# A change to a kernel

A Trainium2 kernel in Tile. Each change is traced through the code before it is run; then its result is given, and at the end why.

## The inputs

From the reference program:

~~~python
D_MODEL = 1024
BATCH = 1
SEQ = 512
DEPTH = 2
CHUNK = 64
Q_BLOCK = 128
N_MIXERS = 2
N_RET_LAYERS = (DEPTH + 1) // 2
N_DIFF_LAYERS = DEPTH // 2
MIX_WIDTH = D_MODEL
MEM_LEN = 256
MEM_HEADS = 4
MEM_HEAD_DIM = 64
MEM_WIDTH = MEM_HEADS * MEM_HEAD_DIM
MAIN_WIDTH = MIX_WIDTH - MEM_WIDTH
RET_HEADS = 6
RET_V_DIM = MAIN_WIDTH // RET_HEADS
RET_QK_DIM = RET_V_DIM // 2
DIFF_HEADS = 6
DIFF_HEAD_DIM = MAIN_WIDTH // (2 * DIFF_HEADS)
DIFF_V_DIM = 2 * DIFF_HEAD_DIM
IN_WIDTH = 3 * MAIN_WIDTH + MEM_WIDTH
FFN_DIM = -(-8 * D_MODEL // (3 * 256)) * 256
EPS = 1e-6
kernel_name = 'hybrid_retention_diffattn_block'
_drawn_inputs = setup_inputs
def setup_inputs(seed: int = 0) -> dict:
    key = jax.random.key(seed)
    ks = jax.random.split(key, 24)
    n = jax.random.normal
    f = jnp.float32
    def gain(k, shape):
        return 1.0 + 0.02 * n(k, shape, f)
    return {
        'x': n(ks[0], (BATCH, SEQ, D_MODEL), f),
        'mem': n(ks[1], (BATCH, MEM_LEN, D_MODEL), f),
        'attn_norm_w': gain(ks[2], (DEPTH, D_MODEL)),
        'w_in': n(ks[3], (DEPTH, D_MODEL, IN_WIDTH), f) * D_MODEL ** -0.5,
        'w_out': n(ks[4], (DEPTH, MIX_WIDTH, D_MODEL), f) * MIX_WIDTH ** -0.5,
        'mem_norm_w': gain(ks[5], (D_MODEL,)),
        'w_mem_kv': n(ks[6], (DEPTH, D_MODEL, 2 * MEM_WIDTH), f) * D_MODEL ** -0.5,
        'mem_q_norm_w': gain(ks[7], (DEPTH, MEM_HEAD_DIM)),
        'mem_k_norm_w': gain(ks[8], (DEPTH, MEM_HEAD_DIM)),
        'ret_gn_w': gain(ks[9], (N_RET_LAYERS, RET_HEADS, RET_V_DIM)),
        'diff_q_norm_w': gain(ks[10], (N_DIFF_LAYERS, DIFF_HEAD_DIM)),
        'diff_k_norm_w': gain(ks[11], (N_DIFF_LAYERS, DIFF_HEAD_DIM)),
        'diff_lambda_q1': 0.1 * n(ks[12], (N_DIFF_LAYERS, DIFF_HEAD_DIM), f),
        'diff_lambda_k1': 0.1 * n(ks[13], (N_DIFF_LAYERS, DIFF_HEAD_DIM), f),
        'diff_lambda_q2': 0.1 * n(ks[14], (N_DIFF_LAYERS, DIFF_HEAD_DIM), f),
        'diff_lambda_k2': 0.1 * n(ks[15], (N_DIFF_LAYERS, DIFF_HEAD_DIM), f),
        'diff_subln_w': gain(ks[16], (N_DIFF_LAYERS, DIFF_V_DIM)),
        'ffn_norm_w': gain(ks[17], (DEPTH, D_MODEL)),
        'w_gate_up': n(ks[18], (DEPTH, D_MODEL, 2 * FFN_DIM), f) * D_MODEL ** -0.5,
        'w_down': n(ks[19], (DEPTH, FFN_DIM, D_MODEL), f) * FFN_DIM ** -0.5,
    }
def setup_inputs(seed=0):
    import zlib
    import numpy as np
    out = dict(_drawn_inputs(seed))
    spreads = {}
    factors = {'mem_norm_w': 8.0,
     'mem_q_norm_w': 8.0,
     'mem_k_norm_w': 8.0,
     'ret_gn_w': 4.634,
     'diff_q_norm_w': 5.833,
     'diff_k_norm_w': 6.27,
     'diff_lambda_q2': 200.0,
     'diff_subln_w': 109.597,
     'ffn_norm_w': 2.803,
     'diff_lambda_q1': 2.959}
    for name, (base, spread) in spreads.items():
        noise = np.random.default_rng([zlib.crc32(name.encode()), seed]).standard_normal(out[name].shape)
        drawn = base * np.exp(spread * noise) if base else spread * noise
        out[name] = __import__('jax').numpy.asarray(drawn.astype(out[name].dtype))
    for name, factor in factors.items():
        out[name] = (out[name] * factor).astype(out[name].dtype)
    return out
~~~

## The kernel

This version passes the check below. Parts that the changes do not touch are left out, as marked.

~~~python
import heapq
import math
from contextlib import ExitStack
import numpy as np
import concourse.bass as bass
import concourse.tile as tile
from concourse import mybir
from concourse._compat import with_exitstack
from concourse.masks import make_identity
F32 = mybir.dt.float32
F32R = mybir.dt.float32r
AF = mybir.ActivationFunctionType
ALU = mybir.AluOpType
AX = mybir.AxisListType
P = 128
D = 1024
T = 512
M = 256
KT = D // P
TT = T // P
DEPTH = 2
H = 6
HM = 4
DH = 64
MAIN = 768
FFN = 2816
NF = FFN // P
EPS = 1e-6
LAM_INIT = 0.8 - 0.6 * math.exp(-0.3)
SUBS = ((0, 8), (8, 16), (16, 22))
CW = 1024
C_ATT, C_FFN, C_MEM = 0, 16, 32
C_MQ, C_MK, C_GN, C_DQ, C_DK, C_SUB, C_LAM = 40, 42, 44, 50, 51, 52, 53
NPAR = C_LAM + 4 * DH
def in_blocks(layer):
    r = lambda a, n: list(range(a, a + n))
    if layer == 0:
        out = [("v1", r(1280, 256) + r(2304, 256)), ("v0", r(768, 512))]
        for p in range(3):
            out += [(f"q{p}", r(p * P, P)), (f"k{p}", r(384 + p * P, P))]
        out += [(f"g{h}", r(1536 + h * P, P)) for h in range(H)]
    else:
        q0, q1, q2 = [(f"qk{p}", r(p * 256, 256) + r(768 + p * 256, 256)) for p in range(3)]
        v0, v1, qc = ("v0", r(1536, 512)), ("v1", r(2048, 256)), ("qc", r(2304, 256))
        out = [q0, v0, qc, q1, q2, v1]
    return out
KV_AT = (2, 0)
def chunk_specs():
    specs = []
    r = lambda a, n: list(range(a, a + n))
    for l in range(DEPTH):
        for j, (name, cols) in enumerate(in_blocks(l)):
            if j == KV_AT[l]:
                for i in range(4):
                    specs.append((("kv", l, i), "w_mem_kv", l, i * 256, 2, r(0, 512)))
            n = len(cols) // P
            for i in range(n):
                specs.append((("in", l, name, i), "w_in", l, i * (D // n), KT // n, cols))
        for d in range(KT):
            specs.append((("out", l, d), "w_out", l, 0, KT, r(d * P, P)))
        for s, (f0, f1) in enumerate(SUBS):
            for f in range(f0, f1):
                for u in range(2):
                    specs.append((("gu", l, f, u), "w_gate_up", l, 0, KT, r(u * FFN + f * P, P)))
            for d in range(KT):
                specs.append((("down", l, s, d), "w_down", l, f0 * P, f1 - f0, r(d * P, P)))
    return specs
SPECS = chunk_specs()
INDEX = {s[0]: i for i, s in enumerate(SPECS)}
DELAY = {("pe", "act"): 0.20, ("pe", "dve"): 0.20, ("act", "pe"): 0.23, ("act", "dve"): 0.14,
         ("act", "pool"): 0.17, ("dve", "pe"): 0.20, ("dve", "act"): 0.13, ("dve", "pool"): 0.16,
         ("pool", "pe"): 0.20, ("pool", "dve"): 0.06, ("pool", "act"): 0.08}
EARLY = 0.3
def region(ap):
    step = ap.ap[0][0]
    lo = ap.offset % step
    return ap.tensor.name, lo, lo + 1 + sum(s * (n - 1) for s, n in ap.ap[1:])
def free_size(ap):
    n = 1
    for d in ap.shape[1:]:
        n *= d
    return n
class Weave:
    def __init__(self):
        self.n, self.q = 0, []
        self.clock = {"pe": 0.0, "dve": 0.0, "act": 0.0, "pool": 0.0, "dma": 0.0}
        self.written = {}
        self.floor = self.last = self.cur = 0.0
    @property
    def t(self):
        return self.clock["pe"]
    def add(self, gen, delay=0.0):
        heapq.heappush(self.q, (self.t + delay, self.n, gen))
        self.n += 1
    def run(self, engine, us, outs, ins):
        start = max(self.clock[engine], self.floor)
        for ap in ins + outs:
            name, lo, hi = region(ap)
            for a, b, end, by in self.written.get(name, ()):
                if a < hi and lo < b and by != engine:
                    start = max(start, end + DELAY.get((by, engine), 0.0))
        end = self.clock[engine] = start + us
        for ap in outs:
            name, lo, hi = region(ap)
            w = [z for z in self.written.get(name, ()) if z[0] < lo or z[1] > hi]
            self.written[name] = w + [(lo, hi, end, engine)]
        self.last = end
        self.cur = max(self.cur, end + 0.2)
    def backlog(self):
        return max(self.clock["dve"], self.clock["act"]) - self.t
    def step(self):
        due, _, gen = heapq.heappop(self.q)
        self.clock["pe"] = max(self.t, due - EARLY)
        self.cur = 0.0
        try:
            delay = next(gen)
        except StopIteration:
            return
        due = max(self.t, self.cur) if delay is None else self.t + delay
        heapq.heappush(self.q, (due, self.n, gen))
        self.n += 1
    def pump(self):
        while self.q and self.q[0][0] <= self.t + EARLY:
            self.step()
    def until(self, cond):
        for _ in range(100000):
            if cond():
                return
            self.step()
        raise RuntimeError("the side streams wait for each other")
class Engine:
    def __init__(self, weave, name, engine):
        self.weave, self.name, self.engine = weave, name, engine
    def __getattr__(self, op):
        call = getattr(self.engine, op)
        def go(out, *args, **kw):
            named = [v for k, v in kw.items() if isinstance(v, bass.AP) and k != "accum_out"]
            ins = [v for v in args if isinstance(v, bass.AP)] + named
            outs = [out] + [v for k, v in kw.items() if k == "accum_out"]
            n = free_size(ins[0] if op == "tensor_reduce" else out)
            if self.name == "pe":
                us = max(0.107, n * 0.000417) * (1 if ins[0].dtype == F32R or op == "transpose" else 4)
            elif self.name == "act":
                us = 0.09 + 0.00084 * n + 0.19 * ("accum_out" in kw)
            elif self.name == "pool":
                us = 0.3 + 0.165 * n if kw.get("op") == ALU.pow else 0.17 + 0.0021 * n
            elif self.name == "dma":
                us = n * P * 4 / 360e3
            else:
                us = 0.07 + 0.00104 * n + 0.06 * any(free_size(v) == 1 and n > 1 for v in ins[1:])
            self.weave.run(self.name, us, outs, ins)
            return call(out, *args, **kw)
        return go
@with_exitstack
def body(ctx: ExitStack, tc: tile.TileContext, x_d, mem_d, w_d, par_d, dec_d, ali_d, out_d):
    nc = tc.nc
    const = ctx.enter_context(tc.tile_pool(name="const", bufs=1))
    sb = ctx.enter_context(tc.tile_pool(name="sb", bufs=1))
    ps = ctx.enter_context(tc.tile_pool(name="ps", bufs=1, space=bass.MemoryType.PSUM))
    W = Weave()
    V, A, G = Engine(W, "dve", nc.vector), Engine(W, "act", nc.scalar), Engine(W, "pool", nc.gpsimd)
    TE, DMA = Engine(W, "pe", nc.tensor), Engine(W, "dma", nc.sync)
    uid = [0]
    def nm(s):
        uid[0] += 1
        return f"{s}_{uid[0]}"
    def page(tag, shape, bufs, dt=F32):
        return sb.tile(shape, dt, tag=tag, name=nm(tag), bufs=bufs)
    CAP = {"wk": 12, "qk": 16, "zo": 6, "tab": 3, "ps": 8, "acc": 4, "o": 2}
    free = dict(CAP)
    banks = [0.0] * CAP["ps"]
    def need(tag, n, also=None):
        W.until(lambda: free[tag] >= n and (also is None or free[also] >= n))
        for z in (tag, also) if also else (tag,):
            free[z] -= n
    def take(**tags):
        while any(free[tag] < n for tag, n in tags.items()):
            yield 0.5
        for tag, n in tags.items():
            free[tag] -= n
    def give(tag, n):
        free[tag] += n
        if tag == "ps":
            for _ in range(n):
                heapq.heappush(banks, W.last)
    def wk(shape, dt=F32):
        return page("wk", shape, CAP["wk"] + 1, dt)
    def qk(shape, dt=F32R):
        return page("qk", shape, CAP["qk"], dt)
    def zo(shape, dt=F32):
        return page("zo", shape, CAP["zo"], dt)
    def tab(shape):
        return page("tab", shape, 3)
    def small(n):
        return page("sm", [P, n], 24)
    def bank():
        b = ps.tile([P, 512], F32, tag="ps", name=nm("ps"), bufs=CAP["ps"])
        W.written[region(b[:, :])[0]] = [(0, 512, heapq.heappop(banks), "dve")]
        return b
    def acc():
        need("ps", 1, "acc")
        return bank()
    def f(ap):
        return ap.bitcast(F32)
    ident = const.tile([P, P], F32, name="ident")
    make_identity(nc, ident)
    ones = const.tile([P, P], F32, name="ones")
    nc.vector.memset(ones, 1.0)
    mhalf = const.tile([P, 16], F32, name="mhalf")
    nc.vector.memset(mhalf, -0.5)
    mvH = const.tile([P, 2, HM, P], F32R, name="mvH")
    mvL = const.tile([P, 2, HM, P], F32R, name="mvL")
    nc.gpsimd.memset(f(mvH), 0.0)
    nc.gpsimd.memset(f(mvL), 0.0)
    mkH = const.tile([P, 2, M], F32R, name="mkH")
    mkL = const.tile([P, 2, M], F32R, name="mkL")
    xT = [const.tile([P, T], F32, name=f"xT{k}") for k in range(KT)]
    par = const.tile([P, NPAR], F32, name="par")
    der = const.tile([P, 8], F32, name="der")
    def col(c):
        return par[:, c:c + 1]
    def mm3(out, a, b, start, stop):
        (aH, aL), (bH, bL) = a, b
        TE.matmul(out, lhsT=aH, rhs=bH, start=start, stop=False)
        TE.matmul(out, lhsT=aH, rhs=bL, start=False, stop=False)
        TE.matmul(out, lhsT=aL, rhs=bH, start=False, stop=stop)
    def transpose(out, src):
        TE.transpose(out, src, ident)
    def split_h(dH, src, scale=None):
        if scale is None:
            A.activation(dH, src, AF.Copy)
        else:
            A.activation(dH, src, AF.Copy, scale=scale)
    def split_l(dH, dL, src, scale=None):
        if scale is None:
            V.tensor_tensor(dL, src, f(dH), op=ALU.subtract)
        else:
            V.scalar_tensor_tensor(dL, src, scale, f(dH), op0=ALU.mult, op1=ALU.subtract)
    def split(dH, dL, src, scale=None):
        split_h(dH, src, scale)
        split_l(dH, dL, src, scale)
    def split_later(*parts):
        for dH, _, *src in parts:
            split_h(dH, *src)
        yield
        for p in parts:
            split_l(*p)
    def power(dst, src, n):
        G.tensor_tensor(dst, src, mhalf[:, :n], op=ALU.pow)
    loaded, staged = {}, {}
    def stage_load(i):
        if i in loaded or i >= len(SPECS):
            return
        n = SPECS[i][4] * len(SPECS[i][5])
        raw = page("wr", [P, CW], 3)
        parts = 2 if i < 4 else 1
        cuts = [slice(j * n // parts, (j + 1) * n // parts) for j in range(parts)]
        for s in cuts:
            DMA.dma_start(raw[:, s], w_d[i][:, s])
        loaded[i] = raw, cuts, n
    def stage(i):
        if i in staged or i >= len(SPECS):
            return
        stage_load(i)
        raw, cuts, n = loaded[i]
        W.floor = W.t
        wH = page("wh", [P, CW], 3, F32R)
        wL = page("wl", [P, CW], 3, F32R)
        for s in cuts:
            split_h(wH[:, s], raw[:, s])
            if SPECS[i][0][0] == "in" and SPECS[i][0][1] == 1:
                G.tensor_tensor(wL[:, s], raw[:, s], f(wH[:, s]), op=ALU.subtract)
            else:
                split_l(wH[:, s], wL[:, s], raw[:, s])
        W.floor = 0.0
        staged[i] = [t[:, :n].rearrange("p (k n) -> p k n", k=SPECS[i][4]) for t in (wH, wL)]
    def chunk(*key):
        i = INDEX[key]
        for j in range(3 if i > 3 else 1):
            stage(i + j)
        return staged.pop(i)
    def xw_page():
        return page("xw", [P, T], 2 * KT, F32R)
    def add_square(sq_sum, s, first):
        if first:
            A.activation(sq_sum, s, AF.Square)
        else:
            sq = tab([P, T])[:, :sq_sum.shape[1]]
            A.activation(sq, s, AF.Square)
            G.tensor_tensor(sq_sum, sq_sum, sq, op=ALU.add)
    def sum_squares(srcs, ntok):
        sq_sum = tab([P, T])[:, :ntok]
        for k, s in enumerate(srcs):
            add_square(sq_sum, s, k == 0)
        return sq_sum
    class Norm:
        pass
    def token_norm(srcs, ntok, out, bc=False, sq_sum=None):
        n = ntok // P
        if sq_sum is None:
            sq_sum = sum_squares(srcs, ntok)
        yield
        yield from take(ps=1)
        pr = bank()
        for t in range(n):
            TE.matmul(pr[:, t:t + 1], lhsT=sq_sum[:, t * P:(t + 1) * P], rhs=ones[:, 0:1], start=True, stop=True)
        m, e, r = [page("r", [P, TT], 8)[:, :n] for _ in range(3)]
        V.tensor_scalar(m, pr[:, :n], 1.0 / D, EPS, op0=ALU.mult, op1=ALU.add)
        V.tensor_scalar(e, m, EPS, None, op0=ALU.mult)
        power(r, m, n)
        give("ps", 1)
        out.m, out.em, out.r = m, e, r
        if bc:
            yield from take(wk=1)
            diag = wk([P, T])
            for t in range(TT):
                V.tensor_scalar(diag[:, t * P:(t + 1) * P], ident, r[:, t:t + 1], None, op0=ALU.mult)
            yield
            give("wk", 1)
            yield from take(ps=1)
            pb = bank()
            TE.matmul(pb, lhsT=ones, rhs=diag, start=True, stop=True)
            out.bc = tab([P, T])
            A.activation(out.bc, pb, AF.Copy)
            give("ps", 1)
    def norm_x(c, bc=False):
        xw = []
        for k in range(KT):
            h_, l_ = xw_page(), xw_page()
            split(h_, l_, xT[k], scale=col(c + k))
            xw.append((h_, l_))
        nrm = Norm()
        W.add(token_norm(xT, T, nrm, bc))
        W.pump()
        return xw, nrm
    def first_norm(c, nrm):
        xw, sq_sum = [], tab([P, T])
        def before(i):
            for k in (2 * i, 2 * i + 1):
                h_, l_ = xw_page(), xw_page()
                split(h_, l_, xT[k], scale=col(c + k))
                xw.append((h_, l_))
            for k in (2 * i, 2 * i + 1):
                add_square(sq_sum, xT[k], k == 0)
            if i == 3:
                W.add(token_norm(None, T, nrm, sq_sum=sq_sum))
        return xw, before
    def tok_block(layer, name, xw, evac, before=lambda i: None):
        accs = []
        for i in range(4):
            before(i)
            wH, wL = chunk("in", layer, name, i)
            for t in range(TT):
                ts = slice(t * P, (t + 1) * P)
                if i == 0:
                    accs.append(acc())
                for kk in range(2):
                    k = 2 * i + kk
                    mm3(accs[t], (xw[k][0][:, ts], xw[k][1][:, ts]), (wH[:, kk, :], wL[:, kk, :]), k == 0, k == KT - 1)
                if i == 3:
                    evac(t, accs[t])
                W.pump()
    def tok_block_half(layer, name, xw, evac):
        ws = [chunk("in", layer, name, i) for i in range(2)]
        for t in range(TT):
            a = acc()
            ts = slice(t * P, (t + 1) * P)
            for k in range(KT):
                w = ws[k // 4]
                mm3(a[:, :256], (xw[k][0][:, ts], xw[k][1][:, ts]), (w[0][:, k % 4, :], w[1][:, k % 4, :]), k == 0, k == KT - 1)
                if k == KT - 1:
                    evac(t, a[:, :256])
                if k % 4 == 3:
                    W.pump()
    def feat_tile(a, w, acts, first=True, last=True):
        for i, (k, act) in enumerate(acts):
            mm3(a, (w[0][:, k, :], w[1][:, k, :]), act, first and i == 0, last and i == len(acts) - 1)
            W.pump()
    def group_norm(src, em, groups, dst):
        n = groups * DH
        sq = wk([P, n])
        A.activation(sq, src, AF.Square)
        ms = small(groups)
        V.tensor_reduce(ms, sq.rearrange("p (g d) -> p g d", d=DH), axis=AX.X, op=ALU.add)
        mt, q = small(groups), small(groups)
        V.tensor_scalar(mt, ms, 1.0 / DH, em, op0=ALU.mult, op1=ALU.add)
        power(q, mt, groups)
        yield
        V.tensor_tensor(dst.rearrange("p (g d) -> p g d", d=DH), src.rearrange("p (g d) -> p g d", d=DH),
                                q.unsqueeze(2).to_broadcast([P, groups, DH]), op=ALU.mult)
    def head_norm(z, po, em):
        sq = wk([P, TT, P])
        A.activation(sq, po.rearrange("p (t e) -> p t e", t=TT), AF.Square)
        ms, mt, q = small(TT), small(TT), small(TT)
        V.tensor_reduce(ms, sq, axis=AX.X, op=ALU.add)
        V.scalar_tensor_tensor(mt, ms, 1.0 / P, em, op0=ALU.mult, op1=ALU.add)
        power(q, mt, TT)
        yield
        V.tensor_tensor(z, po.rearrange("p (t e) -> p t e", t=TT), q.unsqueeze(2).to_broadcast([P, TT, P]), op=ALU.mult)
    def mem_load(layer):
        if layer == 0:
            free["qk"] -= 8
            hs, ls = [[qk([P, 2, M]) for _ in range(4)] for _ in range(2)]
        else:
            hs, ls = [[page("v", [P, 3, M], 8, F32R) for _ in range(3)] for _ in range(2)]
        raws = [zo([P, 2, M]) for _ in range(4)]
        n = 2 if layer == 0 else 3
        wm = [(hs[k // n][:, k % n, :], ls[k // n][:, k % n, :]) for k in range(KT)]
        srcs = [raws[k // 2][:, k % 2, :] for k in range(KT)]
        def load(kp):
            DMA.dma_start(raws[kp], mem_d[kp])
        def prepare(kp):
            for k in (2 * kp, 2 * kp + 1):
                split(*wm[k], srcs[k], scale=col(C_MEM + k))
        return wm, srcs, load, prepare
    def mem_kv(layer, mem, before=lambda i: None):
        wm, srcs, load, prepare = mem
        need("ps", 2, "o")
        accs = [bank() for _ in range(2)]
        for i in range(4):
            before(i)
            wH, wL = chunk("kv", layer, i)
            for m in range(2):
                ms = slice(m * P, (m + 1) * P)
# ... lines 425 to 428 left out
        if layer == 0:
            give("qk", 8)
        mem_norm = Norm()
        W.add(mem_side(layer, accs, srcs, mem_norm), 1.0)
        return mem_norm
    def mem_side(layer, accs, srcs, nrm):
        for m in range(2):
            for par_ in range(2):
                src = accs[m][:, 256:512].rearrange("p (a b d) -> p a b d", a=2, b=2)[:, :, par_, :]
                o = slice(par_ * DH, (par_ + 1) * DH)
                dH, dL = [z[:, m].rearrange("p (a b) d -> p a b d", b=2)[:, :, par_, o] for z in (mvH, mvL)]
                split(dH, dL, src)
        yield from token_norm(srcs, M, nrm)
        yield from take(wk=2)
        mkn = []
        for m in range(2):
            mkn.append(wk([P, 256]))
            yield from group_norm(accs[m][:, :256], nrm.em[:, m:m + 1], 4, mkn[m])
        give("ps", 2)
        give("o", 2)
        yield
        for m in range(2):
            yield from take(ps=1)
            pt = bank()
            for hp in range(2):
# ... lines 454 to 458 left out
        give("wk", 2)
        nrm.done = True
    def qc_evac(layer, t, a, nrm, qcs):
        while not hasattr(nrm, "r"):
            yield 1.0
        yield from take(wk=1)
        qn = wk([P, 256])
        yield from group_norm(a, nrm.em[:, t:t + 1], 4, qn)
        give("ps", 1)
        give("acc", 1)
        yield
        yield from take(ps=1)
        pt = bank()
        for hp in range(2):
            transpose(pt[:, hp * P:(hp + 1) * P], qn[:, hp * P:(hp + 1) * P])
        ts = slice(t * P, (t + 1) * P)
        yield from split_later((qcs[0][:, :, ts], qcs[1][:, :, ts], pt[:, :256].rearrange("p (a b) -> p a b", a=2),
                                der[:, layer:layer + 1]))
        give("wk", 1)
        give("ps", 1)
        qcs[2].append(t)
    def qc_pages():
        return page("qc", [P, 2, T], 2, F32R), page("qc", [P, 2, T], 2, F32R), []
    def mem_attention(qcs, mem_norm, opage, done, pages):
        while len(qcs[2]) < TT or not hasattr(mem_norm, "done"):
            yield 1.0
        yield
        for hp in range(2):
            yield from take(ps=1, o=1)
            po = bank()
            for par_ in range(2):
                rows = slice(par_ * DH, (par_ + 1) * DH)
                hm = 2 * hp + par_
                yield from take(wk=6)
                pts = [wk([P, 2, M]) for _ in range(2)]
                sums, rs = small(4), small(4)
                yield from take(ps=2)
                scs = [bank(), bank()]
                for t in range(TT):
                    mm3(scs[t // 2][:, t % 2 * M:(t % 2 + 1) * M], (qcs[0][rows, hp, t * P:(t + 1) * P], qcs[1][rows, hp, t * P:(t + 1) * P]),
                        (mkH[rows, hp, :], mkL[rows, hp, :]), True, True)
                for tp in range(2):
                    mn = small(2)
# ... lines 502 to 523 left out
                for m in range(2):
                    mm3(po, (mvH[:, m, hm, :], mvL[:, m, hm, :]), parts[m], par_ == 0 and m == 0, par_ == 1 and m == 1)
                give("wk", 6)
            yield from pages()
# ... lines 528 to 530 left out
            give("o", 1)
            done.append((oH, oL))
    def transpose_head(z):
        tb = bank()
        for t in range(TT):
            transpose(tb[:, t * P:(t + 1) * P], z[:, t, :])
        return tb
    def retention_layer(layer, xw, nrm, mem, before):
        vt = [(page("v", [P, MAIN], 8, F32R), page("v", [P, MAIN], 8, F32R)) for _ in range(TT)]
        qcs = qc_pages()
        oT, om, sg = {}, [], {}
        r2 = page("r", [P, TT], 8)
        def evac_v1(t, a):
            split(vt[t][0][:, 512:], vt[t][1][:, 512:], a[:, :256])
            W.add(qc_evac(layer, t, a[:, 256:512], nrm, qcs))
# ... lines 546 to 548 left out
        def evac_v0(t, a):
            split(vt[t][0][:, :512], vt[t][1][:, :512], a)
            give("ps", 1)
            give("acc", 1)
        tok_block(layer, "v0", xw, evac_v0)
        mem_norm = mem_kv(layer, mem, mem[3])
        W.until(lambda: hasattr(nrm, "r"))
        V.tensor_tensor(r2, nrm.r, nrm.r, op=ALU.mult)
        diag = wk([P, T])
        for t in range(TT):
            V.tensor_scalar(diag[:, t * P:(t + 1) * P], ident, nrm.r[:, t:t + 1], None, op0=ALU.mult)
        need("ps", 1)
        pb = bank()
        TE.matmul(pb, lhsT=ones, rhs=diag, start=True, stop=True)
        give("ps", 1)
        need("tab", 1)
        rb = tab([P, T])
        A.activation(rb, pb, AF.Copy)
        pairs = set()
        def qk_proj(p):
            res = []
            for c in "qk":
                a = acc()
                feat_tile(a, chunk("in", layer, f"{c}{p}", 0), list(enumerate(xw)))
                W.until(lambda: free["qk"] >= 7)
                need("qk", 2)
                pairs.add(f"{c}{p}")
                h_, l_ = qk([P, T]), qk([P, T])
                split(h_, l_, a)
                give("ps", 1)
                give("acc", 1)
                res.append((h_, l_))
            return res
        def attend(h, qh, kh):
            rows = slice((h % 2) * DH, (h % 2 + 1) * DH)
            yield from take(tab=1, qk=5)
            dec = tab([P, T])
            DMA.dma_start(dec, dec_d[h])
            big = [(qk([P, T]), qk([P, T])) for _ in range(2)]
            mid = qk([P, 2, 2 * P])
            place = [(big[0][0], big[0][1]), (big[1][0][:, :3 * P], big[1][1][:, :3 * P]),
                     (mid[:, 0, :], mid[:, 1, :]), (big[1][0][:, 3 * P:], big[1][1][:, 3 * P:])]
            sds = []
            yield from take(wk=4)
            for t in range(TT):
                n = T - t * P
                yield from take(ps=1)
                sc = bank()
                js = slice(t * P, (t + 1) * P)
                mm3(sc[:, :n], (kh[0][rows, js], kh[1][rows, js]), (qh[0][rows, t * P:], qh[1][rows, t * P:]), True, True)
                sds.append(wk([P, T])[:, :n])
                V.scalar_tensor_tensor(sds[t], sc[:, :n], r2[:, t:t + 1], dec[:, :n], op0=ALU.mult, op1=ALU.mult)
                give("ps", 1)
# ... lines 602 to 604 left out
                if t == 1:
                    yield
            give("tab", 1)
            if h % 2:
                give("qk", 4)
# ... lines 610 to 613 left out
            yield
            yield from take(ps=1, wk=1)
            po = bank()
            es = slice(h * P, (h + 1) * P)
# ... lines 618 to 623 left out
            yield
            yield from take(ps=1, zo=1)
            po = bank()
            for t in range(TT):
                transpose(po[:, t * P:(t + 1) * P], oe[:, t * P:(t + 1) * P])
            give("wk", 1)
            z = zo([P, TT, P])
            yield from head_norm(z, po, nrm.em)
            give("ps", 1)
            yield
            while h not in sg:
                yield 1.0
            yield from out_pages()
            yield from take(ps=1)
            tb = transpose_head(z)
            y = sg[h]
# ... lines 640 to 643 left out
            oT[h] = (oH, oL)
            give("zo", 1)
            give("wk", 1)
        started = [0]
        def out_pages():
            while free["qk"] < (2 if started[0] == H else 7 if "k2" in pairs else 11):
                yield 0.5
            yield from take(qk=2)
        def lane(p, qh, kh):
            for h in (2 * p, 2 * p + 1):
                while started[0] < h or W.backlog() > 4.0:
                    yield 0.5
                W.add(attend(h, qh, kh))
                yield 1.0
# ... lines 658 to 673 left out
    def diff_layer(layer, xw, nrm, mem_norm):
# ... lines 675 to 679 left out
        def evac_v0(t, a):
            W.until(lambda: hasattr(nrm, "r"))
            split(vt[t][0][:, :512], vt[t][1][:, :512], a, scale=nrm.r[:, t:t + 1])
            give("ps", 1)
            give("acc", 1)
            vready[0].add(t)
        def evac_v1(t, a):
            W.until(lambda: hasattr(nrm, "r"))
            split(vt[t][0][:, 512:], vt[t][1][:, 512:], a, scale=nrm.r[:, t:t + 1])
            give("ps", 1)
            give("acc", 1)
            vready[1].add(t)
# ... lines 692 to 710 left out
        def qk_proj(p):
            res, ready = [], []
            def evac(t, a):
                if t == 0:
                    need("qk", 8)
                    res.extend((qk([P, T]), qk([P, T])) for _ in range(4))
                W.add(evac_qk(res, t, a, ready))
            tok_block(layer, f"qk{p}", xw, evac)
            W.add(lane(p, res, ready))
        def unit(h, a, qT, kT, st):
# ... lines 721 to 739 left out
            for c in range(2):
                V.tensor_tensor_reduce(pr[c], scs[c][:, :n], st["ali"][:, T - n:], scale=1.0, scalar=3.0e38,
                                       op0=ALU.add, op1=ALU.min, accum_out=mn[:, c:c + 1])
                dst = st["s0"][:, a:a + 1] if c == 0 else s1[:, 0:1]
                A.activation(pr[c], pr[c], AF.Exp, bias=mn[:, c:c + 1], scale=-1.0, accum_out=dst)
            give("ps", 2)
            st["started"] = a + 1
            if a == TT - 1:
                give("tab", 1)
            yield
            V.reciprocal(s1[:, 1:2], s1[:, 0:1])
            V.scalar_tensor_tensor(rho, st["s0"][:, a:a + 1], lam, s1[:, 1:2], op0=ALU.mult, op1=ALU.mult)
            V.scalar_tensor_tensor(pr[0], pr[1], rho, pr[0], op0=ALU.mult, op1=ALU.add)
            st["done"].add(a)
            if a % 2 == 0:
                return
            yield
            while a - 1 not in st["done"]:
                yield 0.5
            yield from take(ps=u + 1)
            parts = []
            for i in range(u + 1):
                pt = bank()
                w = 0
                for b in (2 * i, 2 * i + 1):
                    for t in (a - 1, a):
                        if b <= t:
                            transpose(pt[:, w:w + P], st["p"][t][:, b * P:(b + 1) * P])
                            w += P
                parts.append((pt, w))
            parts = [(wk([P, T], F32R)[:, :w], wk([P, T], F32R)[:, :w], pt[:, :w]) for pt, w in parts]
            yield from split_later(*parts)
            give("ps", u + 1)
            yield
            while st["av"] != u or a not in vready[h // 4]:
                yield 0.5
            if u == 0:
                yield from take(ps=1, o=1)
                st["po"] = bank()
            st["av"] += 1
            po = st["po"]
            for b in range(a + 1):
                lo = P if b == a else 0
                w = b % 2 * 2 * P
                part = [z[:, w:w + 2 * P - lo] for z in parts[b // 2][:2]]
                mm3(po[:, (a - 1) * P + lo:(a + 1) * P], (vt[b][0][:, es], vt[b][1][:, es]), part, b == 0, b == a)
            give("wk", 2 * u + 2)
            if a < TT - 1:
                return
            yield from take(wk=1)
            oe = wk([P, T])
            A.activation(oe, po, AF.Copy)
            give("ps", 1)
            give("o", 1)
            yield
            yield from take(ps=1, zo=1, **({"qk": 2} if h < 4 else {}))
            po = bank()
            for t in range(TT):
                transpose(po[:, t * P:(t + 1) * P], oe[:, t * P:(t + 1) * P])
            give("wk", 1)
            es0 = small(TT)
            V.scalar_tensor_tensor(es0, st["s0"], EPS, st["s0"], op0=ALU.mult, op1=ALU.mult)
            z = zo([P, TT, P])
            yield from head_norm(z, po, es0)
            give("ps", 1)
            yield
            yield from take(ps=1)
            tb = transpose_head(z)
            o = qk if h < 4 else lambda s: xw_page()
            oH, oL = o([P, T]), o([P, T])
            yield from split_later((oH, oL, tb, subw))
            give("ps", 1)
            oT[h] = (oH, oL)
            give("zo", 1)
        lanes = []
        def lane(p, res, ready):
            while len(ready) < TT or len(lanes) < p:
                yield 1.0
            yield
            for i in range(2):
                yield from take(tab=1)
                st = {"ali": tab([P, T]), "s0": page("s0", [P, TT], 4), "av": 0, "started": 0, "p": {}, "done": set(),
                      "pages": [[], []]}
                DMA.dma_start(st["ali"], ali_d[2 * p + i])
                for a in range(TT):
                    while free["wk"] < 6 + 2 * (a // 2) or st["started"] < a or W.backlog() > 4.0:
                        yield 0.5
                    if a != 1:
                        yield from take(wk=2)
                        st["pages"][a // 2] += [wk([P, T]) for _ in range(2)]
                    W.add(unit(2 * p + i, a, res[i], res[2 + i], st))
                    yield 0.5
            lanes.append(p)
        W.add(mem_attention(qcs, mem_norm, lambda: zo([P, T], F32R), om, lambda: take(zo=2)))
        for name, _ in in_blocks(layer):
            if name == "v0":
                tok_block(layer, name, xw, evac_v0)
            elif name == "v1":
                tok_block_half(layer, name, xw, evac_v1)
            elif name == "qc":
                tok_block_half(layer, name, xw, lambda t, a: W.add(qc_evac(layer, t, a, nrm, qcs)))
            else:
                qk_proj(int(name[2]))
        return oT, om
    def add_x(d, a, last):
        V.tensor_tensor(xT[d], a, xT[d], op=ALU.add)
        give("ps", 1)
        give("acc", 1)
        if last:
            DMA.dma_start(out_d[d], xT[d])
    def out_proj(layer, oT, om, early):
        late = [h for h in range(H) if h not in early]
        def acts(heads):
            W.until(lambda: all(h in oT for h in heads))
            return [(h, oT[h]) for h in heads]
        def mems():
            W.until(lambda: len(om) == 2)
            return [(H + i, om[i]) for i in range(2)]
        ws, accs = [], []
        for d in range(3):
            ws.append(chunk("out", layer, d))
            accs.append(acc())
            feat_tile(accs[d], ws[d], acts(early) + mems(), True, False)
        for d in range(3):
            feat_tile(accs[d], ws[d], acts(late), False, True)
            add_x(d, accs[d], False)
        for d in range(3, KT):
            w = chunk("out", layer, d)
            a = acc()
            feat_tile(a, w, acts(early) + mems() + acts(late))
            add_x(d, a, False)
        free.update(CAP)
    def swiglu(accs, rb):
        gu = [wk([P, T]), wk([P, T])]
        for u in range(2):
            V.tensor_tensor(gu[u], accs[u], rb, op=ALU.mult)
            give("ps", 1)
            give("acc", 1)
        A.activation(gu[0], gu[0], AF.Silu)
        G.tensor_tensor(gu[1], gu[0], gu[1], op=ALU.mult)
        yH, yL = qk([P, T]), qk([P, T])
        split(yH, yL, gu[1])
        return yH, yL
    def ffn(layer):
        xw, nrm = norm_x(C_FFN + 8 * layer, True)
        for s, (f0, f1) in enumerate(SUBS):
            ys, pending = [], []
            for f_ in range(f0, f1):
                accs = [acc(), acc()]
                for u in range(2):
                    feat_tile(accs[u], chunk("gu", layer, f_, u), list(enumerate(xw)))
                pending.append(accs)
                if not hasattr(nrm, "bc") and len(pending) < 2:
                    continue
                W.until(lambda: hasattr(nrm, "bc"))
                ys += [swiglu(accs, nrm.bc) for accs in pending]
                pending = []
            for d in range(KT):
                a = acc()
                feat_tile(a, chunk("down", layer, s, d), list(enumerate(ys)))
                add_x(d, a, layer == DEPTH - 1 and s == len(SUBS) - 1)
    warm = small(1)
    A.activation(warm, ones[:, 0:1], AF.Exp)
# ... lines 903 to 905 left out
    for _ in range(10):
        TE.matmul(pw[:, :P], lhsT=ones, rhs=ones, start=True, stop=True)
    give("ps", 1)
    for i in range(4):
        for k in (2 * i, 2 * i + 1):
            DMA.dma_start(xT[k], x_d[k])
        if i < 3:
            stage_load(i)
    prod = wk([P, 2 * DH])
    lsum, lexp = small(2), small(2)
# ... lines 916 to 918 left out
    A.activation(lexp, lsum, AF.Exp)
    V.tensor_scalar(der[:, 0:2], par[:, C_MQ:C_MQ + 2], -(DH ** -0.5), None, op0=ALU.mult)
    V.tensor_tensor(der[:, 2:3], lexp[:, 1:2], lexp[:, 0:1], op=ALU.subtract)
    V.tensor_scalar(der[:, 2:3], der[:, 2:3], -LAM_INIT, None, op0=ALU.add)
    V.tensor_scalar(der[:, 3:4], col(C_SUB), 1.0 - LAM_INIT, None, op0=ALU.mult)
    V.tensor_scalar(der[:, 4:5], col(C_DQ), -(DH ** -0.5), None, op0=ALU.mult)
    nrm = Norm()
    xw, before = first_norm(C_ATT, nrm)
# ... lines 927 to 933 left out
    xw, nrm = norm_x(C_ATT + 8)
    out_proj(1, *diff_layer(1, xw, nrm, mem_norm), [0, 1, 2, 3])
    ffn(1)
def tables():
    p = np.arange(P)[:, None]
    c = np.arange(T)[None, :]
    dec = np.zeros((H, P, T), np.float32)
    ali = np.zeros((H, P, T), np.float32)
    for h in range(H):
        g = np.log(1.0 - 2.0 ** (-5.0 - h))
# ... lines 944 to 946 left out
        b = slope * np.abs(p + 384 - c).astype(np.float32)
        ali[h] = np.where((p < 64) & (c >= 448), np.float32(1.0e38), b)
    return dec, ali
def lay_out(inp):
    x = np.ascontiguousarray(inp["x"][0].T).reshape(KT, P, T)
# ... lines 952 to 958 left out
    for l in range(DEPTH):
        par[:, C_ATT + 8 * l:C_ATT + 8 * l + 8] = inp["attn_norm_w"][l].reshape(KT, P).T
        par[:, C_FFN + 8 * l:C_FFN + 8 * l + 8] = inp["ffn_norm_w"][l].reshape(KT, P).T
        par[:, C_MQ + l] = np.tile(inp["mem_q_norm_w"][l], 2)
        par[:, C_MK + l] = np.tile(inp["mem_k_norm_w"][l], 2)
    par[:, C_MEM:C_MEM + 8] = inp["mem_norm_w"].reshape(KT, P).T
    par[:, C_GN:C_GN + H] = inp["ret_gn_w"][0].T
    par[:, C_DQ] = np.tile(inp["diff_q_norm_w"][0], 2)
    par[:, C_DK] = np.tile(inp["diff_k_norm_w"][0], 2)
    par[:, C_SUB] = inp["diff_subln_w"][0]
    lam = [inp[f"diff_lambda_{n}"][0] for n in ("q1", "k1", "q2", "k2")]
    par[:, C_LAM:] = np.broadcast_to(np.concatenate(lam)[None], (P, 4 * DH))
    return x, mem, w, par
def kernel(**inputs):
    import concourse.bacc as _bacc
    from concourse.bass_utils import run_bass_kernel_spmd as _run
    inp = {k: np.asarray(v) for k, v in inputs.items()}
    arrays = dict(zip(("x_t", "mem_t", "w_t", "par_t"), lay_out(inp)))
    arrays["dec_t"], arrays["ali_t"] = tables()
    nc = _bacc.Bacc("TRN2", target_bir_lowering=False, num_devices=1)
    aps = [nc.dram_tensor(k, a.shape, F32, kind="ExternalInput").ap() for k, a in arrays.items()]
    out = nc.dram_tensor("out_t", (KT, P, T), F32, kind="ExternalOutput").ap()
    with tile.TileContext(nc) as tc:
        body(tc, *aps, out)
    r = _run(nc, [arrays], core_ids=[0])
    y = np.asarray(r.results[0]["out_t"]).reshape(D, T)
    return np.ascontiguousarray(y.T).reshape(1, T, D)
~~~

## The check

Each version is built for the chip and then run in the instruction-level simulator with its race detector on. The run must end, and the outputs must be finite and agree with the reference within bounds. A version can fail by a data race, a semaphore race, a deadlock, NaN or inf, wrong values, a read of memory that it has not written, or a refusal by the build. The simulator fills memory that was never written with NaN and refuses most reads of bytes that still belong to an earlier tile. Tile gives a tile its slot at its first write; tiles of one tag take their slots in the order in which the code first writes them, while other ready work may be reordered; a deadlock over slots is found when the kernel is built.

## Change 1, to the kernel above

~~~diff
--- before.py
+++ after.py
@@ -98,7 +98,7 @@
             name, lo, hi = region(ap)
             for a, b, end, by in self.written.get(name, ()):
                 if a < hi and lo < b and by != engine:
-                    start = max(start, end + DELAY.get((by, engine), 0.0))
+                    start = max(start, end + DELAY.get((by, engine), 2.0))
         end = self.clock[engine] = start + us
         for ap in outs:
             name, lo, hi = region(ap)
@@ -148,6 +148,8 @@
                 us = n * P * 4 / 360e3
             else:
                 us = 0.07 + 0.00104 * n + 0.06 * any(free_size(v) == 1 and n > 1 for v in ins[1:])
+            if self.name == "dma":
+                self.weave.clock["dma"] = max(self.weave.clock["dma"], self.weave.t)
             self.weave.run(self.name, us, outs, ins)
             return call(out, *args, **kw)
         return go
@@ -192,7 +194,7 @@
     def tab(shape):
         return page("tab", shape, 3)
     def small(n):
-        return page("sm", [P, n], 24)
+        return page("sm", [P, n], 34)
     def bank():
         b = ps.tile([P, 512], F32, tag="ps", name=nm("ps"), bufs=CAP["ps"])
         W.written[region(b[:, :])[0]] = [(0, 512, heapq.heappop(banks), "dve")]
@@ -274,10 +276,13 @@
                 split_l(wH[:, s], wL[:, s], raw[:, s])
         W.floor = 0.0
         staged[i] = [t[:, :n].rearrange("p (k n) -> p k n", k=SPECS[i][4]) for t in (wH, wL)]
-    def chunk(*key):
+    def chunk(*key, ahead=2):
         i = INDEX[key]
-        for j in range(3 if i > 3 else 1):
+        for j in range(ahead + 1 if i > 3 else 1):
             stage(i + j)
+        for j in range(3, 5):
+            if ahead == 2 and i > 0:
+                stage_load(i + j)
         return staged.pop(i)
     def xw_page():
         return page("xw", [P, T], 2 * KT, F32R)
@@ -295,15 +300,19 @@
         return sq_sum
     class Norm:
         pass
-    def token_norm(srcs, ntok, out, bc=False, sq_sum=None):
+    def token_norm(srcs, ntok, out, bc=False, sq_sum=None, after=lambda: None):
         n = ntok // P
         if sq_sum is None:
+            yield from take(tab=2)
             sq_sum = sum_squares(srcs, ntok)
+        give("tab", 1)
+        after()
         yield
         yield from take(ps=1)
         pr = bank()
         for t in range(n):
             TE.matmul(pr[:, t:t + 1], lhsT=sq_sum[:, t * P:(t + 1) * P], rhs=ones[:, 0:1], start=True, stop=True)
+        give("tab", 1)
         m, e, r = [page("r", [P, TT], 8)[:, :n] for _ in range(3)]
         V.tensor_scalar(m, pr[:, :n], 1.0 / D, EPS, op0=ALU.mult, op1=ALU.add)
         V.tensor_scalar(e, m, EPS, None, op0=ALU.mult)
@@ -316,10 +325,10 @@
             for t in range(TT):
                 V.tensor_scalar(diag[:, t * P:(t + 1) * P], ident, r[:, t:t + 1], None, op0=ALU.mult)
             yield
-            give("wk", 1)
-            yield from take(ps=1)
+            yield from take(ps=1, tab=1)
             pb = bank()
             TE.matmul(pb, lhsT=ones, rhs=diag, start=True, stop=True)
+            give("wk", 1)
             out.bc = tab([P, T])
             A.activation(out.bc, pb, AF.Copy)
             give("ps", 1)
@@ -335,6 +344,7 @@
         return xw, nrm
     def first_norm(c, nrm):
         xw, sq_sum = [], tab([P, T])
+        free["tab"] -= 2
         def before(i):
             for k in (2 * i, 2 * i + 1):
                 h_, l_ = xw_page(), xw_page()
@@ -404,6 +414,7 @@
         else:
             hs, ls = [[page("v", [P, 3, M], 8, F32R) for _ in range(3)] for _ in range(2)]
         raws = [zo([P, 2, M]) for _ in range(4)]
+        free["zo"] -= 4
         n = 2 if layer == 0 else 3
         wm = [(hs[k // n][:, k % n, :], ls[k // n][:, k % n, :]) for k in range(KT)]
         srcs = [raws[k // 2][:, k % 2, :] for k in range(KT)]
@@ -438,7 +449,7 @@
                 o = slice(par_ * DH, (par_ + 1) * DH)
                 dH, dL = [z[:, m].rearrange("p (a b) d -> p a b d", b=2)[:, :, par_, o] for z in (mvH, mvL)]
                 split(dH, dL, src)
-        yield from token_norm(srcs, M, nrm)
+        yield from token_norm(srcs, M, nrm, after=lambda: give("zo", 4))
         yield from take(wk=2)
         mkn = []
         for m in range(2):
@@ -584,6 +595,7 @@
             yield from take(tab=1, qk=5)
             dec = tab([P, T])
             DMA.dma_start(dec, dec_d[h])
+            yield 3.0
             big = [(qk([P, T]), qk([P, T])) for _ in range(2)]
             mid = qk([P, 2, 2 * P])
             place = [(big[0][0], big[0][1]), (big[1][0][:, :3 * P], big[1][1][:, :3 * P]),
@@ -803,6 +815,8 @@
             yield from head_norm(z, po, es0)
             give("ps", 1)
             yield
+            while h >= 4 and not projected:
+                yield 0.5
             yield from take(ps=1)
             tb = transpose_head(z)
             o = qk if h < 4 else lambda s: xw_page()
@@ -811,19 +825,21 @@
             give("ps", 1)
             oT[h] = (oH, oL)
             give("zo", 1)
-        lanes = []
+        lanes, projected = [], []
         def lane(p, res, ready):
             while len(ready) < TT or len(lanes) < p:
                 yield 1.0
             yield
             for i in range(2):
                 yield from take(tab=1)
-                st = {"ali": tab([P, T]), "s0": page("s0", [P, TT], 4), "av": 0, "started": 0, "p": {}, "done": set(),
+                st = {"ali": tab([P, T]), "s0": page("s0", [P, TT], 6), "av": 0, "started": 0, "p": {}, "done": set(),
                       "pages": [[], []]}
                 DMA.dma_start(st["ali"], ali_d[2 * p + i])
                 for a in range(TT):
                     while free["wk"] < 6 + 2 * (a // 2) or st["started"] < a or W.backlog() > 4.0:
                         yield 0.5
+                    if a == 0 and i == 0:
+                        yield 3.0
                     if a != 1:
                         yield from take(wk=2)
                         st["pages"][a // 2] += [wk([P, T]) for _ in range(2)]
@@ -840,6 +856,7 @@
                 tok_block_half(layer, name, xw, lambda t, a: W.add(qc_evac(layer, t, a, nrm, qcs)))
             else:
                 qk_proj(int(name[2]))
+        projected.append(True)
         return oT, om
     def add_x(d, a, last):
         V.tensor_tensor(xT[d], a, xT[d], op=ALU.add)
@@ -857,12 +874,13 @@
             return [(H + i, om[i]) for i in range(2)]
         ws, accs = [], []
         for d in range(3):
-            ws.append(chunk("out", layer, d))
+            ws.append(chunk("out", layer, d, ahead=2 - d))
             accs.append(acc())
             feat_tile(accs[d], ws[d], acts(early) + mems(), True, False)
         for d in range(3):
             feat_tile(accs[d], ws[d], acts(late), False, True)
             add_x(d, accs[d], False)
+            stage(INDEX["out", layer, d] + 3)
         for d in range(3, KT):
             w = chunk("out", layer, d)
             a = acc()
@@ -978,7 +996,7 @@
     nc = _bacc.Bacc("TRN2", target_bir_lowering=False, num_devices=1)
     aps = [nc.dram_tensor(k, a.shape, F32, kind="ExternalInput").ap() for k, a in arrays.items()]
     out = nc.dram_tensor("out_t", (KT, P, T), F32, kind="ExternalOutput").ap()
-    with tile.TileContext(nc) as tc:
+    with tile.TileContext(nc) as tc, tc.manual_schedule():
         body(tc, *aps, out)
     r = _run(nc, [arrays], core_ids=[0])
     y = np.asarray(r.results[0]["out_t"]).reshape(D, T)
~~~

### Trace

1. The hunks in order.
 - `Weave.run`: the default `DELAY` goes from 0.0 to 2.0, so cross-engine pairs not listed cost 2 µs in the host model.
 - `Engine.go`: the model's dma clock is raised to the PE clock.
 - `small`: tag "sm" goes from 24 to 34 slots.
 - `chunk`: new `ahead`, plus `stage_load(i + 3)` and `stage_load(i + 4)`, on tags "wr", "wh" and "wl".
 - `token_norm`, `first_norm`: the three "tab" slots are now counted; `after` is called once the sums are issued; the diag page is given after its matmul.
 - `mem_load`, `mem_side`: four "zo" pages are counted and later given.
 - `attend`, `lane`: `yield 3.0` after DMAs; "s0" goes from 4 to 6.
 - `unit`: heads 4 and 5 wait for `projected`.
 - `out_proj`: `ahead=2 - d`, and a `stage` after each late group.
 - `kernel`: `tc.manual_schedule()` is entered.

2. Model clocks. `DELAY` and `clock["dma"]` change only the order in which Python emits instructions. They touch no operand. The counters in `free` still gate emission, so these lines alone cannot create an access.

3. Space, per partition.
 - The const pool holds ident 512, ones 512, mhalf 64, mvH and mvL 8192, mkH and mkL 4096, xT 16384, par 1236 (about 1248) and der 32. That is 31040.
 - The sb pool holds wk 13×2048 = 26624, qk 32768, zo 12288, tab 6144, wr+wh+wl 9×4096 = 36864, xw 32768, v 8×3072 = 24576 and qc 8192. That is 180224.
 - At 32 bytes each, sm 24, r 8 and s0 4 add 1152. The total before is 212416, against about 208 KiB by the Trainium skill's SBUF page.
 - The change adds 12×32 = 384, giving 212800. It fits with little to spare, if hidden lines add no other tag.

4. "tab" counts. `first_norm` lowers 3 to 1: `sq_sum` plus one rotating `sq`. `token_norm` gives 1 after the squares and 1 after the matmuls, which returns the count to 3. With `bc`, `take(tab=2)` gives 1, the two gives restore 3, and `take(ps=1, tab=1)` leaves 2. That last one is not given back in `ffn(0)`, so the diff layer runs with 2. `norm_x` needs 2 and gets them, and a lane needs 1 at a time, returned at `if a == TT - 1`. In `out_proj`, `free.update(CAP)` restores 3 before `ffn(1)`. Is any take larger than what can come free? None of the printed ones is.

5. Diag page. Before, `give("wk", 1)` came before the matmul that reads `diag`; now it follows it. A later wk writer is therefore emitted after that read. The move is sound.

6. "zo" counts. `mem_load` takes 6 to 2, and `after=lambda: give("zo", 4)` runs once the squares of `srcs` have been issued. Those squares are the last printed reads of the raw pages, since `prepare` runs earlier in `mem_kv`. Heads need one zo each, and 2 are available. The exact place of `mem_load(1)` is left out.

7. `projected`. Heads 4 and 5 write `xw_page` slots, whose earlier tiles are read by the "v1" projection. The wait holds no PSUM bank, because `give("ps", 1)` comes before it. `projected.append(True)` follows the block loop, whose own needs are ps and acc. No cycle is seen here.

8. `out_proj`. "wh" has 3 slots. Trip d=0 stages i, i+1 and i+2; d=1 and d=2 add none. After the late matmuls of d=0, `stage(INDEX["out", layer, d] + 3)` reuses the slot of ws[0], whose last read has been emitted. The same holds for d=1 and d=2. The raw loads of i+3 and i+4 at d=0 occupy 2 of the 3 "wr" slots. This closes.

9. A steady trip of `chunk`, say i=40. It stages 40, 41, 42 (38's and 39's calls already did 40 and 41) and consumes their raws. It then loads 43 and 44, with 43 already loaded by the previous call. At most two raws are outstanding, in index order, against 3 slots.

10. The first trips of `chunk`, where `if i > 3 else 1` stages only i itself. Specs 0..3 are the four chunks of layer 0 "v1" (512 columns, n = 4), and 4..7 are "v0". The startup loop has `if i < 3: stage_load(i)`, so raws 0, 1 and 2 hold the three slots.
 - i=0: stage(0) splits raw 0. `i > 0` is false, so nothing is loaded. Held: 1, 2.
 - i=1: stage(1) splits raw 1. Then stage_load(4) and stage_load(5) run. Held: 2, 4, 5.
 - i=2: stage(2) splits raw 2. Then stage_load(5) returns at once and stage_load(6) runs. Held: 4, 5, 6.
 - i=3: stage(3) calls `stage_load(3)`, and raw 3 needs a fourth slot.
 Spec 3 is skipped by the guard at i=0 and by `range(3, 5)` at i=1, whose first index is 4.

11. Can raw 3 get a slot? Raws 4, 5 and 6 are released only after their `split_h` and `split_l` reads, which are issued at chunk(4). In program order those Activation and Vector instructions follow the splits of raw 3, and the splits of raw 3 wait for its DMA. The DMA waits for a slot from 4, 5 or 6, so the cycle is closed.

12. Could reordering break it, if the schedule were not manual? The splits of 4 write new "wh" and "wl" tiles, and tiles of one tag get their first write in code order, so wh of 3 precedes wh of 4. That also leads back to raw 3. The cycle stands under either order.

13. Does some other line load spec 3 earlier? The printed calls of `stage_load` are the startup loop, `stage` and `chunk`; `before` in `first_norm` has none. Parts of `retention_layer` and of the lines after `first_norm` are left out. On the printed lines, spec 3 is first loaded at i=3. Had it been loaded before chunk(1), raws 4, 5 and 6 would only queue behind 2 and 3, and no cycle would form.

14. Remaining places. `yield 3.0` in `attend` and `lane` only delays emission while a tab is held. "s0" at 6 and "sm" at 34 only loosen. What `manual_schedule` checks beyond order is not shown.

15. Weighing. Space is tight but fits, and the tab, zo, wk and xw counts hold. The skipped spec 3 fills all three "wr" slots with later chunks and leaves the needed one waiting on them. On the printed lines this occurs on every schedule, in the first block of the kernel, so the slot deadlock found at the build is the forecast. The doubt is a possible load of spec 3 in the lines left out.

Verdict before the run: it deadlocks (chance of passing: 22 in 100).

### Result

The version deadlocked.

~~~text
DeadlockException: Deadlock detected!
Tile wr_69_311 (needed by I-312, InstDMACopy from kernel.py::154) is waiting for a slot of tag 'wr' of pool 'sb' (bufs=3); all of that tag's slots are held by wr_52_223, wr_53_225, wr_62_271.
If the tiles on a line above must be live at the same time, raise bufs= for their tag or give some of them another tag.
  line 999, in kernel: with tile.TileContext(nc) as tc, tc.manual_schedule():
~~~

## Trying a fix

Step 10 found it: wr_69_311 is raw 3, loaded through line 154; wr_52_223, wr_53_225 and wr_62_271 are raws 4, 5 and 6, filling bufs=3. Early calls must load i+2 and i+3. The same overrun of three slots, in "wh"/"wl", is printed in tok_block_half and mended.

~~~diff
--- before.py
+++ after.py
@@ -281,5 +281,5 @@
         for j in range(ahead + 1 if i > 3 else 1):
             stage(i + j)
-        for j in range(3, 5):
+        for j in (3, 4) if i > 3 else (2, 3):
             if ahead == 2 and i > 0:
                 stage_load(i + j)
@@ -372,5 +372,5 @@
                 W.pump()
     def tok_block_half(layer, name, xw, evac):
-        ws = [chunk("in", layer, name, i) for i in range(2)]
+        ws = [chunk("in", layer, name, i, ahead=2 - i) for i in range(2)]
         for t in range(TT):
             a = acc()
~~~

After chunks 1, 2 and 3 the held raws are 2-4, 3-5 and 4-6, so none is skipped and three slots suffice. In tok_block_half the second call no longer stages a fourth "wh" page before the first page's matmuls are emitted. Space is unchanged. The remaining risk is a second slot shortage under manual_schedule, in "sm" or in left-out lines, or a changed emission order in the side streams. Chance of passing: 77 in 100.

The patched version passed the check.

The run confirms that the two edits together build and give right values; the patched version was not run on a chip. The first edit cures the fault. "Early calls must load i+2 and i+3" is too strong: raw 3 only has to get a slot before raws 4, 5 and 6 hold all three. The `tok_block_half` edit gives up the second call's look-ahead, and no run tested it alone, so its need is unproven.

## Why change 1 failed

A raw page must get its slot before pages that are split after it hold every slot of the tag, because a page is freed only after its last read. That rule comes from the code and the message. Before the change `chunk` issued no raw loads of its own: after the startup loads of specs 0 to 2, `stage` loaded each spec just before splitting it, so none could be passed over.

On a chip. The build stops while the instructions are being ordered, so no program exists and nothing reaches a chip.

The trace in hindsight. Steps 10 and 11 decided it, and both hold.

Step 7 is false in "whose own needs are ps and acc": the block loop also runs `need("qk", 8)` in `qk_proj`. Its conclusion survives, because heads 4 and 5 start only once the third `qk_proj` has its pages, leaving "v1".

The message settles step 13's doubt: no left-out line had loaded spec 3 earlier. No step follows `tok_block_half`, where the second `chunk` call stages a page beyond the three slots while the first page is still unread. The first build stopped before the later tab, zo and `projected` changes were tested; in the patched version they passed together with the rest.

To carry over. When a change adds prefetch at fixed offsets to a staging routine whose stage depth differs in its first calls, list the loads call by call against the slot count and check that no skipped index is left to be loaded after later ones have filled every slot.
